# A change to a kernel

A Trainium2 kernel in raw Bass. Each change is traced through the code before it is run; then its result is given, and at the end why.

## The inputs

From the reference program:

~~~python
D_MODEL = 1024
BATCH = 1
SEQ = 256
DEPTH = 1
DEC_BATCH = 8
DEC_SEQ = 4
PAST_LEN = 2048
PAGE_SIZE = 128
N_META = 16
D_MIX = D_MODEL
D_A = 3 * D_MIX // 8
D_B = D_MIX // 4
D_C = D_MIX - D_A - D_B
N_BLK_A = 8
BLK_A = D_A // N_BLK_A
CONV_A = 4
RG_C = 8.0
CONV_B = 31
N_HEADS_C = 4
DV_C = D_C // N_HEADS_C
DK_C = DV_C // 2
D_QK_C = N_HEADS_C * DK_C
GATE_RANK = 16
GATE_TAU = 16.0
CHUNK_C = 64
D_IN = 2 * D_A + 2 * D_B + 2 * D_QK_C + 2 * D_C + GATE_RANK
N_EXPERTS = 32
TOP_K = 4
D_FF = D_MODEL
SWIGLU_LIMIT = 7.0
SWIGLU_ALPHA = 1.702
MOE_BLOCK = 128
DEEPNORM_ALPHA = (2 * DEPTH) ** 0.25
DEEPNORM_BETA = (8 * DEPTH) ** -0.25
LN_EPS = 1e-5
kernel_name = "hymba_rglru_conformer_gla_moe_step"
~~~

The reference program's inputs, by name, type and shape:

~~~text
x_prompt: float32 [1, 256, 1024]
x_sample: float32 [8, 4, 1024]
state_conv_a: float32 [1, 8, 3, 384]
state_rglru: float32 [1, 8, 384]
state_conv_b: float32 [1, 8, 30, 256]
state_gla: float32 [1, 8, 4, 48, 96]
meta_tokens: float32 [16, 1024]
ln0_g: float32 [1024]
ln0_b: float32 [1024]
w_in: float32 [1, 1024, 2448]
conv_a_w: float32 [1, 4, 384]
conv_a_b: float32 [1, 384]
w_rg: float32 [1, 8, 48, 48]
b_rg: float32 [1, 384]
w_ig: float32 [1, 8, 48, 48]
b_ig: float32 [1, 384]
lru_lambda: float32 [1, 384]
conv_b_w: float32 [1, 31, 256]
conv_b_b: float32 [1, 256]
ln_b_g: float32 [1, 256]
ln_b_b: float32 [1, 256]
w_gate2: float32 [1, 16, 192]
b_gate: float32 [1, 192]
gla_norm_g: float32 [1, 96]
w_out: float32 [1, 1024, 1024]
ln1_g: float32 [1, 1024]
ln1_b: float32 [1, 1024]
router_w: float32 [1, 1024, 32]
router_b: float32 [1, 32]
moe_w1: float32 [1, 32, 1024, 2048]
moe_b1: float32 [1, 32, 2048]
moe_w2: float32 [1, 32, 1024, 1024]
moe_b2: float32 [1, 32, 1024]
ln2_g: float32 [1, 1024]
ln2_b: float32 [1, 1024]
~~~

## The kernel

This version passes the check below. Parts that the changes do not touch are left out, as marked.

~~~python
from contextlib import ExitStack
import concourse.bass as bass
from concourse import mybir
from concourse.alu_op_type import AluOpType as ALU
F32 = mybir.dt.float32
I32 = mybir.dt.int32
U32 = mybir.dt.uint32
ACT = mybir.ActivationFunctionType
AX = mybir.AxisListType
P = 128
D = 1024
KT = D // P
SEQ, META = 256, 16
NSEQ, DSEQ = 8, 4
SAMP = NSEQ * DSEQ
TOUT = SEQ + SAMP
TALL = TOUT + META
T2 = SAMP + META
DA, DB, DC = 384, 256, 384
MA, MB, MC = DA // P, DB // P, DC // P
WA, WB = 4, 31
# ... lines 22 to 26 left out
NE, TOPK = 32, 4
DF = 1024
LIMIT, SALPHA = 7.0, 1.702
ALPHA = 2.0 ** 0.25
# ... lines 31 to 41 left out
GROUP = 4
SLOT = 2048
CAP = 64
# ... lines 45 to 50 stand in the diff
        "KT1", "ST0", "SC1e", "SC1o", "O2q", "O2s", "O1e", "O1o", "ST1", "OA", "OB", "MU", "W00", "W01", "VAR", "YC2",
        "YC0", "P2", "YC1", "W10", "W11", "P00", "P01", "H2", "LG2", "P10", "P11", "H0a", "H0b", "LG0",
        "H1a", "H1b", "LG1", "POS"]
J = {name: n for n, name in enumerate(JOBS)}
ST_OUT = 1 + 2 * NH + 4 + 1 + NSEQ
class Steps:
    def __init__(self, eng, own):
        self.eng, self.own, self.count, self.last = eng, own, {}, None
    def do(self, ins, sem=None):
        if isinstance(sem, tuple):
            ins.then_inc(sem[0], 1)
            self.last = sem
            return
        sem = self.own if sem is None else sem
        ins.then_inc(sem, 1)
        self.count[id(sem)] = self.count.get(id(sem), 0) + 1
        self.last = (sem, self.count[id(sem)])
    def settle(self):
        self.eng.wait_ge(*self.last)
    def then(self, ins, sem=None):
        self.do(ins, sem)
        self.settle()
def build_kernel(nc, x_prompt, x_sample, state_conv_a, state_rglru, state_conv_b, state_gla, meta_tokens, ln0_g, ln0_b,
                 w_in, conv_a_w, conv_a_b, w_rg, b_rg, w_ig, b_ig, lru_lambda, conv_b_w, conv_b_b, ln_b_g, ln_b_b,
                 w_gate2, b_gate, gla_norm_g, w_out, ln1_g, ln1_b, router_w, router_b, moe_w1, moe_b1, moe_w2, moe_b2,
                 ln2_g, ln2_b, y_prompt, y_sample, o_conv_a_p, o_rglru_p, o_conv_b_p, o_gla_p, o_conv_a_s, o_rglru_s,
                 o_conv_b_s, o_gla_s):
    with ExitStack() as ctx:
        def sb(name, shape, dt=F32):
            return ctx.enter_context(nc.sbuf_tensor(name, shape, dt))
        def sem(name):
            return ctx.enter_context(nc.semaphore(name))
        W_MEM = 44340
        ring = sb("ring", [P, W_MEM])
        xt = sb("xt", [P, 3, D])
        lnbc = sb("lnbc", [P, 2, D])
        hT = sb("hT", [P, KT, TALL])
        ident = sb("ident", [P, P])
        ones = sb("ones", [P, P])
# ... lines 90 to 94 left out
        rst = sb("rst", [P, 3, 2])
# ... lines 96 to 101 left out
        selx = sb("selx", [P, NE + 1])
# ... lines 103 to 106 left out
        def part(phase, *shape):
            n = 1
            for s in shape:
                n *= s
            a = top[phase]
            top[phase] = a + n
            assert top[phase] <= W_MEM, (phase, top[phase])
            v = ring[:, a:a + n]
            if len(shape) == 2:
                v = v.rearrange("p (a b) -> p a b", b=shape[1])
            if len(shape) == 3:
                v = v.rearrange("p (a b c) -> p a b c", b=shape[1], c=shape[2])
            return v
# ... lines 120 to 143 left out
        G = part("mixer", 2, TALL)
# ... lines 145 to 190 left out
        placed = {name: (c0, n) for name, c0, n in blocks}
# ... lines 192 to 197 left out
        assert off <= 10 * SLOT
        def freed_by(a, b):
            return max((job for x, y, job in spans if x < b and a < y), key=J.get)
# ... lines 201 to 206 stand in the diff
        putT = part("moe", 3 * P)
        eout = part("moe", 2, 512)
        g1 = part("moe", 512)
# ... lines 210 to 216 stand in the diff
        lg = part("moe", 3, NE)
        v8 = part("moe", 3, 8)
        i8 = part("moe", 3 * 8)
        i8u = i8.bitcast(U32).rearrange("p (a b) -> p a b", a=3)
        i8f = part("moe", 3, TOPK)
        e4 = part("moe", 3, TOPK)
        sm = part("moe", 3, 4)
        oh = part("moe", 3, TOPK * NE)
        ohg = part("moe", 3, TOPK * NE)
        M = part("moe", 3, NE)
        nmx = part("moe", 4)
        bank = [ctx.enter_context(nc.psum_tensor(f"bank{n}", [P, 512], F32)) for n in range(8)]
# ... lines 229 to 234 left out
        ld_ln = sem("ld_ln")
# ... lines 236 to 241 left out
        ld_moe = sem("ld_moe")
# ... lines 243 to 260 left out
        h1_ready = sem("h1_ready")
        top_ready, top_exp = sem("top_ready"), sem("top_exp")
        mask_ready, routed, y_started = sem("mask_ready"), sem("routed"), sem("y_started")
        gates_ready, counts_full = sem("gates_ready"), sem("counts_full")
        moe_consts, moe_cleared, ix_ready = sem("moe_consts"), sem("moe_cleared"), sem("ix_ready")
        ld_router = sem("ld_router")
        st_out, out_stored = sem("st_out"), sem("out_stored")
        pick_ready, bsel_ready, put_ready = sem("pick_ready"), sem("bsel_ready"), sem("put_ready")
        gather_full, xT_ready = sem("gather_full"), sem("xT_ready")
        g1_ready, l1_ready, t_done = sem("g1_ready"), sem("l1_ready"), sem("t_done")
        sg_ready, act_ready = sem("sg_ready"), sem("act_ready")
        actT_full, actT_ready = sem("actT_full"), sem("actT_ready")
        putT_full, putT_ready = sem("putT_full"), sem("putT_ready")
        out_ready = sem("out_ready")
# ... lines 275 to 280 stand in the diff
            eng.wait_ge(bank_read[J[job] % 8], J[job] // 8 + 1)
        def bk(job):
            return bank[J[job] % 8]
# ... lines 284 to 286 left out
        rows = [P, P, SAMP]
        rows0 = [P, P, T2]
        cols = [(0, P), (P, 2 * P), (2 * P, 2 * P + SAMP)]
        def head(h):
            return 64 * (h % 2), h // 2
        def w1_piece(e, s):
            return moe_w1[0, bass.ds(e, 1), s * P:(s + 1) * P, :].rearrange("a p c -> p (a c)")
        def w2_piece(e, s):
            r = (s - 8) * 2 * P
            return moe_w2[0, bass.ds(e, 1), r:r + 2 * P, :].rearrange("a (t p) c -> p (a t) c", p=P)
        @block.sync
        def _(sp):
            sp.dma_start(xt[:, 0, :], x_prompt[0, 0:P, :]).then_inc(ld_x[0], 16)
            sp.dma_start(xt[:, 1, :], x_prompt[0, P:2 * P, :]).then_inc(ld_x[1], 16)
            sp.dma_start(lnrow[0:8, :], ln0_g.rearrange("(k p) -> k p", p=P)).then_inc(ld_lncol, 16)
            sp.wait_ge(zeroed_x2, 1)
            sp.dma_start(xt[0:SAMP, 2, :], x_sample.rearrange("b t c -> (b t) c")).then_inc(ld_x[2], 16)
            sp.dma_start(xt[SAMP:T2, 2, :], meta_tokens).then_inc(ld_x[2], 16)
            def load_win(name):
                c0, n = placed[name]
                sp.dma_start(win[name], w_in[0, :, c0:c0 + n].rearrange("(k p) n -> p k n", p=P)).then_inc(ld_win[name], 16)
# ... lines 308 to 311 left out
            for n, a in enumerate((conv_a_b, b_rg, b_ig, lru_lambda)):
# ... lines 313 to 317 left out
            for n, a in enumerate((conv_b_b, ln_b_g, ln_b_b)):
# ... lines 319 to 323 left out
            sp.dma_start(lnbc[:, 0, :], ln0_g.rearrange("(a c) -> a c", a=1).to_broadcast([P, D])).then_inc(ld_ln, 16)
            sp.dma_start(lnbc[:, 1, :], ln0_b.rearrange("(a c) -> a c", a=1).to_broadcast([P, D])).then_inc(ld_ln, 16)
            sp.dma_start(wr[:, :, :], router_w[0].rearrange("(k p) e -> p k e", p=P)).then_inc(ld_router, 16)
            sp.dma_start(rb[:, :], router_b.to_broadcast([P, NE])).then_inc(ld_router, 16)
# ... lines 328 to 341 left out
            sp.dma_start(lnbc[:, 0, :], ln1_g.to_broadcast([P, D])).then_inc(ld_ln, 16)
            sp.dma_start(lnbc[:, 1, :], ln1_b.to_broadcast([P, D])).then_inc(ld_ln, 16)
            filled(sp, "YC1")
            sp.wait_ge(yb_ready, MB)
            sp.wait_ge(S0_decayed, 2)
            copied(sp, "ST1")
# ... lines 348 to 355 stand in the diff
                sp.dma_start(ring[:, s * SLOT:(s + 1) * SLOT].rearrange("p (t c) -> p t c", t=2),
                             moe_w2[0, 0, (s - 8) * 2 * P:(s - 7) * 2 * P, :].rearrange("(t p) c -> p t c", p=P)
                             ).then_inc(w_full[s], 16)
# ... lines 359 to 364 stand in the diff
                        continue
                    ei = e + i if isinstance(e, int) else sp.snap(e + i)
                    for c in range(PIECES):
# ... lines 368 to 372 left out
                        dst = ring[:, s * SLOT:(s + 1) * SLOT]
                        if c >= 8:
                            dst = dst.rearrange("p (t c) -> p t c", t=2)
                        sp.wait_ge(w_used, PIECES * n + k - SLOTS + 1)
                        sp.dma_start(dst, src).then_inc(w_full[s], 16)
# ... lines 378 to 381 left out
            n_pass = sp.value_load(npass[0:1, 0:1], min_val=1, max_val=PASSES)
            with sp.If(n_pass > 1):
                with sp.Fori(1, n_pass) as r:
                    with sp.Fori(0, NE // GROUP) as g:
# ... lines 386 to 394 stand in the diff
            st = Steps(pool, pool_step)
            st.do(pool.memset(xt[:, 2, :], 0.0), zeroed_x2)
            st.do(pool.memset(ident[:, :], 0.0))
            st.do(pool.memset(ones[:, :], 1.0))
            st.do(pool.memset(bg[:, :], 0.0), cleared)
            st.then(pool.memset(wg2[:, :], 0.0))
            st.then(pool.affine_select(out=ident[:, :], in_=ident[:, :], compare_op=ALU.not_equal, fill=1.0, base=0,
# ... lines 402 to 414 left out
            for g, w in enumerate((w_rg, w_ig)):
# ... lines 416 to 426 left out
            pool.dma_start(gnorm[:, :], gla_norm_g[0:1, :].to_broadcast([P, DV])).then_inc(ld_gnorm, 16)
# ... lines 428 to 445 left out
            st.then(pool.memset(valid[:, 2:3], 0.0))
            st.do(pool.memset(valid[0:SAMP, 2:3], 1.0), moe_consts)
# ... lines 448 to 455 stand in the diff
                for half in ("X%da" % t, "X%db" % t) if t < 2 else ("X2",):
                    filled(pool, half)
                n = rows0[t]
                st.then(pool.tensor_tensor(xt[0:n, t, :], xt[0:n, t, :], lnbc[0:n, 0, :], ALU.mult))
                st.do(pool.tensor_tensor(xt[0:n, t, :], xt[0:n, t, :], lnbc[0:n, 1, :], ALU.add), h0_ready)
# ... lines 461 to 480 left out
            for t in range(3):
                r4 = (r_sb[:, t, :] if t < 2 else r2[0:SAMP, :]).rearrange("p (h e) -> p h e", e=DV)
                st.do(pool.tensor_tensor(r4, r4, g4[0:rows[t]].to_broadcast([rows[t], NH, DV]), ALU.mult), rg_ready)
            filled(pool, "O2q")
            pool.wait_ge(eg_ready, 1)
            def values_by_sequence(p):
                for q in range(2):
                    h = 2 * p + q
                    st.do(pool.tensor_tensor(vm[0:SAMP, q, :, :],
                                             v_sb[0:SAMP, 2, h * DV:(h + 1) * DV].unsqueeze(1).to_broadcast([SAMP, NSEQ, DV]),
                                             sseq[:, :].unsqueeze(2).to_broadcast([SAMP, NSEQ, DV]), ALU.mult),
                          vm_ready if q else None)
            values_by_sequence(0)
            for p in range(2):
                st.do(pool.tensor_tensor(S0[:, p, :, :], S0[:, p, :, :], eg[:, p, 2:].unsqueeze(2).to_broadcast([P, NSEQ, DV]),
# ... lines 496 to 514 left out
                pool.dma_start(o_conv_b_s[0, n, WB - 1 - DSEQ:WB - 1, :], packOB[r:r + DSEQ, :]).then_inc(st_out, 16)
            pool.wait_ge(st_out, 16 * ST_OUT)
            filled(pool, "YC1")
# ... lines 518 to 533 stand in the diff
            def root(t, i, k):
                n = rows0[t]
                if k:
                    n = rows[t]
                act.wait_ge(var_ready, 3 * k + i + 1)
                st.do(act.activation(rst[0:n, t, 0:1], rst[0:n, t, 0:1], ACT.Sqrt), std_ready)
            for t in range(3):
# ... lines 541 to 543 left out
                st.do(act.activation(xt[0:n, t, :], xt[0:n, t, :], ACT.Identity, bias=rst[0:n, t, 1:2], scale=rst[0:n, t, 0:1]),
                      xhat_ready)
            copied(act, "LNC")
            for job, t, k0 in (("X0a", 0, 0), ("X1a", 1, 0)):
                filled(act, job)
                for k in range(4):
                    st.do(act.activation(hT[:, k0 + k, cols[t][0]:cols[t][1]], bk(job)[:, k * P:(k + 1) * P], ACT.Identity,
                                         bias=lncol[:, 8 + k0 + k:9 + k0 + k], scale=lncol[:, k0 + k:k0 + k + 1]),
                          read_of(job) if k == 3 else None)
            filled(act, "Z")
            st.do(act.activation(zT[0:RANK, :], bk("Z")[0:RANK, 0:TALL], ACT.Copy), read_of("Z"))
            filled(act, "Q0")
            st.do(act.activation(q_sb[:, 0, :], bk("Q0")[:, 0:TOUT], ACT.Copy, scale=DK ** -0.5), read_of("Q0"))
# ... lines 557 to 559 left out
            st.then(act.activation(E[0], E[0], ACT.Exp, scale=-1.0))
            st.do(act.activation(E[0], E[0], ACT.Ln, bias=1.0), softplus_done)
            act.wait_ge(lam_in, 1)
            st.then(act.activation(cneg[:, 2, :], cneg[:, 2, :], ACT.Exp, scale=-1.0))
            st.do(act.activation(cneg[:, 2, :], cneg[:, 2, :], ACT.Ln, bias=1.0), lam_exp)
            filled(act, "Q1")
            st.do(act.activation(q_sb[:, 1, :], bk("Q1")[:, 0:TOUT], ACT.Copy, scale=DK ** -0.5), read_of("Q1"))
            for p in range(2):
                filled(act, f"K{p}")
                st.do(act.activation(k_sb[:, p, :], bk(f"K{p}")[:, 0:TALL], ACT.Copy), read_of(f"K{p}"))
# ... lines 570 to 572 left out
            for n in range(4):
                a, m = divmod(n, 2)
                st.do(act.activation(uS[:, m, 4 * a:4 * a + 4, 0:WB - 1], v[:, a, m, :, :], ACT.Copy),
                      read_of("SS") if n == 3 else None)
            for m in range(MA):
                b = bk(f"XA{m}")
                filled(act, f"XA{m}")
                st.do(act.activation(xaP[:, m, WA - 1:WA - 1 + META], b[:, TOUT:TALL], ACT.Copy))
                st.do(act.activation(xaP[:, m, WA - 1 + META:], b[:, 0:SEQ], ACT.Copy))
                st.do(act.activation(xaS[:, m, :, WA - 1:], b[:, SEQ:TOUT].rearrange("p (s t) -> p s t", t=DSEQ), ACT.Copy),
# ... lines 583 to 585 left out
            def exps(e, sign, biased, bias0, whole):
                for p in range(2):
                    for n, (c0, c1) in enumerate(biased):
                        st.do(act.activation(e[:, p, c0:c1], G[:, p, c0:c1], ACT.Exp, bias=gcol[:, p, bias0 + n:bias0 + n + 1],
                                             scale=sign * it))
                st.do(act.activation(e[:, :, whole[0]:whole[1]], G[:, :, whole[0]:whole[1]] if whole[2] is None else whole[2],
                                     ACT.Exp, scale=sign * it if whole[2] is None else it), exp_ready)
# ... lines 593 to 595 left out
            st.do(act.activation(E[0][:, :, 0:TOUT], G[:, :, 0:TOUT], ACT.Exp, scale=it), exp_ready)
            st.do(act.activation(eg[:, :, 0:2], G[:, :, P - 1:2 * P:P], ACT.Exp, scale=it))
            st.do(act.activation(eg[:, :, 2:], G[:, :, SEQ + DSEQ - 1:TOUT:DSEQ], ACT.Exp, scale=it), eg_ready)
            act.wait_ge(exp_used, 2)
            exps(E[1], -1.0, cols[0:2] + [(TOUT, TALL)], 4, (SEQ, TOUT, gl[:, :, SEQ:TOUT]))
            for m in range(MB):
# ... lines 602 to 608 stand in the diff
            st.do(act.activation(v_sb[:, 0, :], bk("V0")[:, 0:DC], ACT.Copy), read_of("V0"))
            for g, dst in (("RG", ra), ("IG", iu)):
                for m in range(MA):
                    filled(act, f"{g}{m}")
                    c = 5 if g == "RG" else 6
                    st.do(act.activation(dst[:, m, :], bk(f"{g}{m}")[:, 0:TALL], ACT.Sigmoid, bias=colA[:, m, c:c + 1]),
                          read_of(f"{g}{m}"))
            filled(act, "V1")
            st.do(act.activation(v_sb[:, 1, :], bk("V1")[:, 0:DC], ACT.Copy), read_of("V1"))
            act.wait_ge(lam_ready, 1)
            st.settle()
            for m in range(MA):
                st.do(act.activation(tsq[:, m, :], ra[:, m, :], ACT.Tanh, scale=cneg[:, 1, m:m + 1]))
            st.settle()
            for m in range(MA):
                st.do(act.activation(ra[:, m, :], ra[:, m, :], ACT.Exp, scale=cneg[:, 0, m:m + 1]), a_ready)
# ... lines 625 to 629 left out
            def transposed_o(t):
                filled(act, f"YC{t}")
                st.do(act.activation(yT[:, MA + MB:, cols[t][0]:cols[t][1]],
                                     bk(f"YC{t}")[:, 0:MC * P].rearrange("p (k c) -> p k c", c=P)[:, :, 0:rows[t]], ACT.Copy),
# ... lines 634 to 636 left out
            for t in range(2):
                filled(act, f"R{t}")
                st.do(act.activation(r_sb[0:rows[t], t, :], bk(f"R{t}")[0:rows[t], 0:DC], ACT.Silu), read_of(f"R{t}"))
            filled(act, "O2q")
            for o in range(2):
                st.do(act.activation(o_sb[0:SAMP, 2, :].rearrange("p (a b e) -> p a b e", b=2, e=DV)[:, :, o, :],
                                     bk("O2q")[o * SAMP:(o + 1) * SAMP, 0:2 * DV].rearrange("p (a e) -> p a e", a=2), ACT.Copy),
                      read_of("O2q") if o else None)
            for job, dst, n, w in (("OA", packOA, 36, DA), ("OB", packOB, 62, DB)):
                filled(act, job)
                st.do(act.activation(dst, bk(job)[0:n, 0:w], ACT.Copy), read_of(job))
# ... lines 648 to 656 left out
            for m in range(MB):
                st.do(act.activation(yT[:, MA + m, 0:TOUT], uc[:, m, :], ACT.Silu, scale=colB[:, m, WB + 1:WB + 2],
                                     bias=colB[:, m, WB + 2:WB + 3]), yb_ready)
# ... lines 660 to 662 left out
            st.do(act.activation(p2[0:SAMP, 0:512], bk("P2")[0:SAMP, :], ACT.Copy))
            st.do(act.activation(p2[0:SAMP, 512:D], bk("P2")[64:64 + SAMP, :], ACT.Copy), read_of("P2"))
            def transposed_h(job, t, k0, nk):
                filled(act, job)
                w = rows[t]
                st.do(act.activation(hT[:, k0:k0 + nk, cols[t][0]:cols[t][1]],
                                     bk(job)[:, 0:nk * w].rearrange("p (k c) -> p k c", c=w), ACT.Copy), read_of(job))
            def exp_top(n, t):
                act.wait_ge(top_ready, n + 1)
                st.do(act.activation(e4[:, t, :], v8[:, t, 0:TOPK], ACT.Exp, bias=sm[:, t, 0:1]), top_exp)
# ... lines 673 to 676 left out
            transposed_h("H0b", 0, 4, 4)
            root(1, 2, 1)
            transposed_h("H1a", 1, 0, 4)
# ... lines 680 to 689 stand in the diff
                with act.Fori(0, NE // GROUP) as g:
                    for q in range(2):
                        pi = r * PAIRS + 2 * g + q
                        for j in range(2):
                            n = 2 * pi + j
                            act.wait_ge(g1_ready, n + 1)
                            act.activation(sg[:, :], g1[:, :], ACT.Sigmoid, scale=SALPHA).then_inc(sg_ready, 1)
                            act.wait_ge(actT_full, n + 1)
                            act.activation(actT[:, :, :], bank[3][:, :].rearrange("p (k c) -> p k c", c=P), ACT.Copy
                                           ).then_inc(actT_ready, 1)
                            if j == 1:
                                act.wait_ge(putT_full, pi + 2)
                                act.activation(putT[:, :], bank[3][:, 0:3 * P], ACT.Copy).then_inc(putT_ready, 1)
                            act.wait_ge(w_used, PIECES * n + PIECES)
                            for h in range(2):
                                act.activation(eout[64 * j:64 * j + 64, h, :], bank[4][64 * h:64 * h + 64, :], ACT.Copy
# ... lines 706 to 713 stand in the diff
        def _(dve):
            st = Steps(dve, dve_step)
            def row_stats(src, t, n, signal):
                for c in range(2):
                    st.do(dve.bn_stats(stat[0:n, t, c, :], src[0:n, t, c * 512:(c + 1) * 512]))
                st.settle()
                st.then(dve.bn_aggr(mv[0:n, t, :], stat[0:n, t, :, :].rearrange("p a b -> p (a b)")))
                st.do(dve.tensor_scalar(rst[0:n, t, 0:1], mv[0:n, t, 1:2], EPS, None, ALU.add), var_ready)
                dve.wait_ge(std_ready, st.count[id(var_ready)])
                st.then(dve.reciprocal(rst[0:n, t, 0:1], rst[0:n, t, 0:1]))
                st.do(dve.scalar_tensor_tensor(rst[0:n, t, 1:2], mv[0:n, t, 0:1], -1.0, rst[0:n, t, 0:1], ALU.mult, ALU.mult),
                      signal)
            def layer_norm(src, t, n, signal):
                for c in range(2):
                    st.do(dve.bn_stats(stat[0:n, t, c, :], src[0:n, t, c * 512:(c + 1) * 512]))
                st.settle()
                st.then(dve.bn_aggr(mv[0:n, t, :], stat[0:n, t, :, :].rearrange("p a b -> p (a b)")))
                st.do(dve.tensor_scalar(rst[0:n, t, 0:1], mv[0:n, t, 1:2], EPS, None, ALU.add), var_ready)
                st.do(dve.scalar_tensor_tensor(src[0:n, t, :], src[0:n, t, :], mv[0:n, t, 0:1], lnbc[0:n, 0, :],
                                               ALU.subtract, ALU.mult))
                dve.wait_ge(std_ready, st.count[id(var_ready)])
                st.then(dve.reciprocal(rst[0:n, t, 0:1], rst[0:n, t, 0:1]))
                st.do(dve.scalar_tensor_tensor(src[0:n, t, :], src[0:n, t, :], rst[0:n, t, 0:1], lnbc[0:n, 1, :],
                                               ALU.mult, ALU.add), signal)
            st.do(dve.memset(rsq[:, :, :], 1.0))
            for t in range(3):
                dve.wait_ge(ld_x[t], 16 if t < 2 else 32)
                row_stats(xt, t, rows0[t], ln0_stats)
            filled(dve, "LNC")
            st.then(dve.tensor_copy(lncol[:, :], bk("LNC")[:, 0:16]), read_of("LNC"))
            def scaled(job, t, k0, nk, w):
                filled(dve, job)
                c0 = cols[t][0]
# ... lines 747 to 775 left out
            for p in range(2):
                last = G[:, p, SEQ + DSEQ - 1:TOUT:DSEQ]
# ... lines 778 to 868 left out
            def scores_out(c):
                for par, o in (("e", 0), ("o", 1)):
                    job = f"SC{c}{par}"
                    filled(dve, job)
                    if c < 2:
                        dst = sc[:, o::2, :]
                        src = bk(job)[:, 0:2 * P].rearrange("p (a b) -> p a b", a=2)
                        msk = upper[:, :].unsqueeze(1).to_broadcast([P, 2, P])
                    else:
                        dst = sc2[0:SAMP, o::2, :]
# ... lines 879 to 958 left out
            st.do(dve.tensor_tensor(uc[:, :, :], uc[:, :, :], brst[:, :].unsqueeze(1).to_broadcast([P, MB, TOUT]), ALU.mult),
# ... lines 960 to 964 left out
            def ln1(i, t):
                n = rows[t]
                dve.wait_ge(h0_ready, t + 1)
                if t == 2:
                    copied(dve, "P2")
                    st.do(dve.scalar_tensor_tensor(xt[0:n, t, :], xt[0:n, t, :], ALPHA, p2[0:n, :], ALU.mult, ALU.add))
                else:
                    for c in range(2):
                        job, w = f"P{t}{c}", slice(c * 512, (c + 1) * 512)
                        filled(dve, job)
                        st.do(dve.scalar_tensor_tensor(xt[0:n, t, w], xt[0:n, t, w], ALPHA, bk(job)[0:n, :], ALU.mult, ALU.add),
                              read_of(job))
                st.settle()
                dve.wait_ge(ld_ln, 64)
                layer_norm(xt, t, n, h1_ready)
            def top(t):
                n = rows[t]
                filled(dve, f"LG{t}")
                st.then(dve.tensor_tensor(lg[0:n, t, :], bk(f"LG{t}")[0:n, 0:NE], rb[0:n, :], ALU.add), read_of(f"LG{t}"))
# ... lines 984 to 987 left out
                st.then(dve.tensor_tensor(oh[:, t, :].rearrange("p (k e) -> p k e", e=NE),
                                          io32[:, :].unsqueeze(1).to_broadcast([P, TOPK, NE]),
                                          i8f[:, t, :].unsqueeze(2).to_broadcast([P, TOPK, NE]), ALU.is_equal))
# ... lines 991 to 1001 stand in the diff
            ln1(2, 1)
            top(0)
            top(1)
            def make_pick(m):
                for j in range(2):
                    for t in range(3):
                        ins = dve.tensor_scalar(pick[:, t, j * CAP:(j + 1) * CAP], io64[:, :], posm[:, t, bass.ds(m + j, 1)], None,
                                                ALU.is_equal)
                ins.then_inc(pick_ready, 1)
# ... lines 1011 to 1021 stand in the diff
            st.then(dve.tensor_tensor(e4[:, :, :], e4[:, :, :], sm[:, :, 2:3].to_broadcast([P, 3, TOPK]), ALU.mult))
            st.then(dve.tensor_tensor(ohg.rearrange("p t (k e) -> p (t k) e", e=NE), oh.rearrange("p t (k e) -> p (t k) e", e=NE),
                                      e4.rearrange("p t k -> p (t k)").unsqueeze(2).to_broadcast([P, 3 * TOPK, NE]), ALU.mult))
            st.do(dve.tensor_reduce(gates[:, :, :], ohg.rearrange("p t (k e) -> p t e k", e=NE), AX.X, ALU.add), gates_ready)
            filled(dve, "POS")
            st.settle()
            place = ohg[:, 0, 0:3 * NE].rearrange("p (t e) -> p t e", e=NE)
            st.then(dve.tensor_tensor(place, bk("POS")[:, 0:3 * NE].rearrange("p (t e) -> p t e", e=NE), M[:, :, :], ALU.mult))
            for r in range(PASSES):
                st.do(dve.tensor_scalar(posm[:, :, r * NE:(r + 1) * NE], place, -1.0 - CAP * r, None, ALU.add))
                if r == 0:
                    st.settle()
                    make_pick(0)
            dve.wait_ge(counts_full, 1)
            st.then(dve.reduce_max(nmx[:, 0:1], bank[4][:, 0:NE], AX.X))
            for r in range(1, PASSES):
                st.do(dve.tensor_scalar(npass_f[:, r:r + 1], nmx[:, 0:1], float(CAP * r), None, ALU.is_gt))
            st.settle()
            st.then(dve.tensor_reduce(npass_f[:, 0:1], npass_f[:, 1:PASSES], AX.X, ALU.add))
            st.then(dve.tensor_scalar(npass_f[:, 0:1], npass_f[:, 0:1], 1.0, None, ALU.add))
# ... lines 1042 to 1044 left out
            dve.wait_ge(y_started, 1)
            n_pass = dve.value_load(npass[0:1, 0:1], min_val=1, max_val=PASSES)
            with dve.Fori(0, n_pass) as r:
                with dve.Fori(0, NE // GROUP) as g:
                    for q in range(2):
                        pi = r * PAIRS + 2 * g + q
                        dve.wait_ge(gather_full, 2 * pi + 2)
                        batch_out(q, 1)
                        make_pick(2 * pi + 2)
                        for j in range(2):
                            n, e = 2 * pi + j, GROUP * g + 2 * q + j
                            dve.wait_ge(w_used, PIECES * n + KT)
                            dve.tensor_scalar(g1[:, :], bank[0][:, :], LIMIT, None, ALU.min).then_inc(g1_ready, 1)
                            dve.tensor_scalar(l1[:, :], bank[1][:, :], LIMIT, -LIMIT, ALU.min, ALU.max).then_inc(l1_ready, 1)
                            dve.wait_ge(l1_ready, n + 1)
                            dve.scalar_tensor_tensor(l1[:, :], l1[:, :], 1.0, g1[:, :], ALU.add, ALU.mult).then_inc(t_done, 1)
# ... lines 1061 to 1063 left out
                            make_bsel(e + 1, 1 - j)
                            for t in range(3):
                                ins = dve.tensor_scalar(put[:, t, j * CAP:(j + 1) * CAP], io64[:, :], posm[:, t, bass.ds(n, 1)],
# ... lines 1067 to 1085 stand in the diff
                n = J[name]
                assert n == job.n, name
                job.n += 1
# ... lines 1089 to 1092 left out
            def chain(out, pairs):
                for n, (a, b) in enumerate(pairs):
                    ins = pe.matmul(out, a, b, start=n == 0, stop=n == len(pairs) - 1)
                return ins
            def transposes(parts):
                for out, src, k in parts:
                    ins = pe.transpose(out, src, ident[0:k, 0:k])
# ... lines 1100 to 1103 left out
            def x_job(name, t, k0, nk, w):
                pe.wait_ge(xhat_ready, t + 1)
                job(name, lambda b: transposes([(b[:, k * w:(k + 1) * w], xt[0:w, t, (k0 + k) * P:(k0 + k + 1) * P], w)
# ... lines 1107 to 1125 left out
            def project_rows(name, t, c):
                c0 = cols[t][0]
# ... lines 1128 to 1183 left out
            def scores_jobs(c):
                c0, c1 = cols[c]
# ... lines 1186 to 1193 left out
            def outputs_jobs(c):
                c0, c1 = cols[c]
# ... lines 1196 to 1279 left out
            def emit_p2(b):
                order = [k for k in range(KT) if not MA <= k < MA + MB] + list(range(MA, MA + MB))
                for i, k in enumerate(order):
# ... lines 1283 to 1296 left out
            def h_job(name, t, k0, nk, n_ready):
                pe.wait_ge(h1_ready, n_ready)
                w = rows[t]
                job(name, lambda b: transposes([(b[:, k * w:(k + 1) * w], xt[0:w, t, (k0 + k) * P:(k0 + k + 1) * P], w)
                                                for k in range(nk)]))
            def logits_job(t, *parts):
                def emit(b):
                    for k in range(KT):
                        if k % (KT // len(parts)) == 0:
                            copied(pe, parts[k * len(parts) // KT])
                        ins = pe.matmul(b[0:rows[t], 0:NE], hT[:, k, cols[t][0]:cols[t][1]], wr[:, k, :],
                                        start=k == 0, stop=k == KT - 1)
                    return ins
# ... lines 1310 to 1318 stand in the diff
            logits_job(2, "H2")
            p_jobs(1)
            h_job("H0a", 0, 0, 4, 2)
            h_job("H0b", 0, 4, 4, 2)
# ... lines 1323 to 1329 stand in the diff
            h_job("H1b", 1, 4, 4, 3)
            logits_job(1, "H1a", "H1b")
            def places(b):
                for i, t in enumerate(TILES):
                    for u in TILES[:i]:
                        pe.matmul(b[:, t * NE:(t + 1) * NE], ones[:, :], M[:, u, :], start=u == TILES[0], stop=False)
# ... lines 1336 to 1342 left out
            for t in range(3):
                ins = pe.matmul(bank[4][:, 0:NE], ones[:, :], M[:, t, :], start=t == 0, stop=t == 2)
            ins.then_inc(counts_full, 1)
            def gather(half):
                for k in range(4 * half, 4 * half + 4):
                    out = bank[(2, 5)[k // 4]][:, (k % 4) * 2 * CAP:(k % 4 + 1) * 2 * CAP]
# ... lines 1349 to 1361 stand in the diff
            for t in range(3):
                ins = pe.transpose(bank[3][0:NE, t * P:(t + 1) * P], gates[:, t, :], ident[:, :])
            ins.then_inc(putT_full, 1)
            pe.wait_ge(routed, 1)
            n_pass = pe.value_load(npass[0:1, 0:1], min_val=1, max_val=PASSES)
            with pe.Fori(0, n_pass) as r:
                with pe.Fori(0, NE // GROUP) as g:
                    uses = (r * (NE // GROUP) + g) * (GROUP * PIECES // SLOTS)
                    for q in range(2):
                        pi = r * PAIRS + 2 * g + q
                        for j in range(2):
                            n = 2 * pi + j
# ... lines 1374 to 1377 left out
                            for k in range(KT):
                                if j == 0 and k == 3:
                                    gather(1)
                                if j == 0 and k % 4 == 0:
                                    pe.wait_ge(xT_ready, 2 * pi + 1 + k // 4)
                                at_ = slot_of(k)
                                for b in range(2):
                                    for h in range(2):
                                        c = at_ + (2 * b + h) * 512
                                        ins = pe.matmul(bank[b][64 * h:64 * h + 64, :], xT[:, q, k, j * CAP:(j + 1) * CAP],
                                                        ring[:, c:c + 512], start=False, stop=k == KT - 1)
# ... lines 1389 to 1403 stand in the diff
                                for t in range(3):
                                    ins = pe.transpose(bank[3][:, t * P:(t + 1) * P], put[:, t, :], ident[:, :])
# ... lines 1406 to 1413 stand in the diff
                                    c = at_ + k % 2 * D + h * 512
                                    a = actT[:, k % 4, (k // 4) * CAP:(k // 4 + 1) * CAP]
                                    ins = pe.matmul(bank[4][64 * h:64 * h + 64, :], a, ring[:, c:c + 512],
# ... lines 1417 to 1427 stand in the diff
        "moe_b1", "moe_w2", "moe_b2", "ln2_g", "ln2_b"]
_OUTS = [(1, SEQ, D), (NSEQ, DSEQ, D), (1, 1, WA - 1, DA), (1, 1, DA), (1, 1, WB - 1, DB), (1, 1, NH, DK, DV),
         (1, NSEQ, WA - 1, DA), (1, NSEQ, DA), (1, NSEQ, WB - 1, DB), (1, NSEQ, NH, DK, DV)]
def kernel(**inputs):
# ... lines 1432 to 1440 left out
    for i, shape in enumerate(_OUTS):
# ... lines 1442 to 1445 left out
~~~

## The check

Each version is built for the chip and then run in the instruction-level simulator with its race detector on. The run must end, and the outputs must be finite and agree with the reference within bounds. A version can fail by a data race, a semaphore race, a deadlock, NaN or inf, wrong values, a read of memory that it has not written, or a refusal by the build. The simulator fills memory that was never written with NaN and refuses most reads of bytes that still belong to an earlier tile. The race detector takes semaphore waits and drains, with what follows from them, as order. Queue order serves between TensorE's matmuls and transposes, except in the row-tile case below; on another engine it does not order a compute instruction's write after an earlier compute instruction's read, whatever the distance. It also counts as data races, when nothing orders them, two engines on one PSUM bank and 32-partition quadrant, reads included; two matmuls from different row tiles of one tiling mode into one bank and quadrant; and two Pool instructions in which different Q7 cores both read or both write the same 16 partitions, the cores being counted from each operand's start partition. A wait on an engine's compute instruction covers its earlier compute instructions. Most reads of SBUF or PSUM bytes last written under another tensor's name are refused, padding included.

## Change 1, to the kernel above

~~~diff
--- before.py
+++ after.py
@@ -45,6 +45,9 @@
 PASSES = -(-TOUT // CAP)
 PAIRS = NE // 2
 TILES = (2, 0, 1)
+QD = D // 4
+NCOMB = 5
+COMB_BANK = (6, 7, 5, 2, 6)
 JOBS = ["LNC", "X0a", "X0b", "X1a", "X1b", "X2", "Z", "Q0", "G0", "G1", "Q1", "K0", "K1", "SA", "SB", "SS",
         "XA0", "XA1", "XA2", "GB0", "VB0", "GB1", "VB1", "VR2", "V0", "RG0", "RG1", "RG2", "IG0", "IG1", "IG2",
         "V1", "GA0", "GA1", "GA2", "KT2", "SC2e", "SC2o", "R0", "STM", "KT0", "SC0e", "SC0o", "R1", "O0e", "O0o",
@@ -201,6 +204,8 @@
         wout = ring[:, 8 * SLOT:12 * SLOT].rearrange("p (k n) -> p k n", n=D)
         p2 = ring[:, vm_at:vm_at + D]
         Y = part("moe", 3, D)
+        Yq = part("moe", QD)
+        lnq = part("moe", 2, QD)
         xT = hT.rearrange("p a b -> p (a b)")[:, 0:2 * KT * 2 * CAP].rearrange("p (q k c) -> p q k c", q=2, k=KT)
         pick = part("moe", 3, 2 * CAP)
         put = part("moe", 3, 2 * CAP)
@@ -210,7 +215,7 @@
         l1 = part("moe", 512)
         sg = part("moe", 512)
         actT = part("moe", 4, P)
-        b1_sb = part("moe", 2 * DF)
+        b1_sb = part("moe", 2, 512)
         bsel = part("moe", 2, CAP)
         posm = part("moe", 3, PASSES * NE + 2)
         gates = part("moe", 3, NE)
@@ -275,6 +280,7 @@
         comb_full, y_added = sem("comb_full"), sem("y_added")
         ln2_stats, y_hat = sem("ln2_stats"), sem("y_hat")
         y_done = [sem(f"y_done{t}") for t in range(3)]
+        ld_lnq = sem("ld_lnq")
         def filled(eng, job):
             eng.wait_ge(bank_full, J[job] + 1)
         def copied(eng, job):
@@ -348,8 +354,10 @@
             for s in range(PIECES, SLOTS):
                 sp.dma_start(ring[:, s * SLOT:(s + 1) * SLOT], moe_w1[0, 1, (s - PIECES) * P:(s - PIECES + 1) * P, :]
                              ).then_inc(w_full[s], 16)
-            sp.wait_ge(moe_cleared, 5)
-            sp.dma_start(b1_sb[0:NE, :], moe_b1[0]).then_inc(ld_moe, 16)
+            sp.wait_ge(moe_cleared, 4)
+            for b in range(2):
+                sp.dma_start(b1_sb[NE * b:NE * b + NE, :, :], moe_b1[0, :, b * DF:(b + 1) * DF].rearrange("e (h c) -> e h c", h=2)
+                             ).then_inc(ld_moe, 16)
             sp.dma_start(eout[0:NE, :, :], moe_b2[0].rearrange("e (h c) -> e h c", h=2)).then_inc(ld_moe, 16)
             filled(sp, "P11")
             for s in range(8, PIECES):
@@ -359,6 +367,10 @@
             sp.wait_ge(h1_ready, 3)
             sp.dma_start(lnbc[:, 0, :], ln2_g.to_broadcast([P, D])).then_inc(ld_ln, 16)
             sp.dma_start(lnbc[:, 1, :], ln2_b.to_broadcast([P, D])).then_inc(ld_ln, 16)
+            for q in range(4):
+                for i, v in enumerate((ln2_g, ln2_b)):
+                    sp.dma_start(lnq[SAMP * q:SAMP * q + SAMP, i, :], v[:, q * QD:(q + 1) * QD].to_broadcast([SAMP, QD])
+                                 ).then_inc(ld_lnq, 16)
             def load_group(e, n, first=0):
                 for i in range(GROUP):
                     if (i + 1) * PIECES <= first:
@@ -386,9 +398,13 @@
                         load_group(GROUP * g, NE * r + GROUP * g)
             for t in TILES:
                 sp.wait_ge(y_done[t], 1)
-                dst = y_prompt[0, t * P:(t + 1) * P, :] if t < 2 else y_sample.rearrange("b t c -> (b t) c")
-                sp.dma_start(dst, Y[0:rows[t], t, :]).then_inc(out_stored, 16)
-            sp.wait_ge(out_stored, 48)
+                if t < 2:
+                    sp.dma_start(y_prompt[0, t * P:(t + 1) * P, :], Y[:, t, :]).then_inc(out_stored, 16)
+                else:
+                    rows_out = y_sample.rearrange("b t c -> (b t) c")
+                    for q in range(4):
+                        sp.dma_start(rows_out[:, q * QD:(q + 1) * QD], Yq[SAMP * q:SAMP * q + SAMP, :]).then_inc(out_stored, 16)
+            sp.wait_ge(out_stored, 96)
             sp.wait_ge(st_out, 16 * ST_OUT)
         @block.gpsimd
         def _(pool):
@@ -448,8 +464,11 @@
             st.then(pool.iota(iraw[:, 0:CAP], pattern=[[1, CAP]], base=0, channel_multiplier=0))
             st.do(pool.tensor_copy(io64[:, :], iraw[:, 0:CAP]), moe_consts)
             st.do(pool.tensor_copy(io32[:, :], iraw[:, 0:NE]), moe_consts)
-            st.do(pool.tensor_copy(selx[:, 0:NE], ident[:, 0:NE]), moe_consts)
-            st.do(pool.tensor_copy(selx[:, NE:NE + 1], ident[:, 0:1]), moe_consts)
+            st.settle()
+            for b in range(2):
+                r = slice(NE * b, NE * b + NE)
+                st.then(pool.tensor_copy(selx[r, 0:NE], ident[r, NE * b:NE * b + NE]), moe_consts)
+                st.then(pool.tensor_copy(selx[r, NE:NE + 1], ident[r, NE * b:NE * b + 1]), moe_consts)
             pool.wait_ge(ld_ln, 32)
             for t in range(3):
                 pool.wait_ge(xhat_ready, t + 1)
@@ -518,16 +537,12 @@
             pool.wait_ge(h1_ready, 1)
             st.do(pool.memset(lg[:, 2, :], 0.0), moe_cleared)
             st.do(pool.memset(posm[:, :, PASSES * NE:], -1.0), moe_cleared)
-            st.do(pool.memset(b1_sb[:, :], 0.0), moe_cleared)
             st.do(pool.memset(eout[:, :, :], 0.0), moe_cleared)
             st.do(pool.memset(putT[:, :], 0.0), moe_cleared)
-            pool.wait_ge(h1_ready, 3)
-            st.do(pool.tensor_scalar(Y[:, 0:2, :], xt[:, 0:2, :], ALPHA, None, ALU.mult))
-            st.do(pool.tensor_scalar(Y[0:SAMP, 2, :], xt[0:SAMP, 2, :], ALPHA, None, ALU.mult), y_started)
-            pool.wait_ge(ld_ln, 96)
-            pool.wait_ge(y_hat, 1)
-            st.then(pool.tensor_tensor(Y[0:SAMP, 2, :], Y[0:SAMP, 2, :], lnbc[0:SAMP, 0, :], ALU.mult))
-            st.do(pool.tensor_tensor(Y[0:SAMP, 2, :], Y[0:SAMP, 2, :], lnbc[0:SAMP, 1, :], ALU.add), y_done[2])
+            pool.wait_ge(ld_lnq, 16 * 8)
+            pool.wait_ge(y_hat, 4)
+            st.then(pool.tensor_tensor(Yq[:, :], Yq[:, :], lnq[:, 0, :], ALU.mult))
+            st.do(pool.tensor_tensor(Yq[:, :], Yq[:, :], lnq[:, 1, :], ALU.add), y_done[2])
         @block.scalar
         def _(act):
             st = Steps(act, act_step)
@@ -602,7 +617,7 @@
                 filled(act, f"GB{m}")
                 st.do(act.activation(sgb[:, m, :], bk(f"GB{m}")[:, 0:TALL], ACT.Sigmoid), read_of(f"GB{m}"))
             filled(act, "VR2")
-            act.wait_ge(moe_consts, 5)
+            act.wait_ge(moe_consts, 7)
             st.do(act.activation(v_sb[0:T2, 2, :], bk("VR2")[0:T2, 0:DC], ACT.Copy))
             st.do(act.activation(r2[0:SAMP, :], bk("VR2")[64:64 + SAMP, 0:DC], ACT.Silu), read_of("VR2"))
             filled(act, "V0")
@@ -680,10 +695,13 @@
             transposed_h("H1b", 1, 4, 4)
             for n, t in enumerate(TILES):
                 exp_top(n, t)
+            for q in range(4):
+                st.do(act.activation(Yq[SAMP * q:SAMP * q + SAMP, :], xt[0:SAMP, 2, q * QD:(q + 1) * QD], ACT.Copy, scale=ALPHA))
+            st.do(act.activation(Y[:, 0:2, :], xt[:, 0:2, :], ACT.Copy, scale=ALPHA), y_started)
             act.wait_ge(routed, 1)
             n_pass = act.value_load(npass[0:1, 0:1], min_val=1, max_val=PASSES)
             act.wait_ge(putT_full, 1)
-            act.wait_ge(moe_cleared, 5)
+            act.wait_ge(moe_cleared, 4)
             act.activation(putT[0:NE, 0:2 * P], bank[3][0:NE, 0:2 * P], ACT.Copy).then_inc(out_ready, 1)
             act.activation(putT[0:NE, 2 * P:3 * P], bank[3][0:NE, 2 * P:3 * P], ACT.Copy).then_inc(putT_ready, 1)
             with act.Fori(0, n_pass) as r:
@@ -706,8 +724,9 @@
                                                ).then_inc(out_ready, 1)
             root(2, 0, 2)
             act.wait_ge(ln2_stats, 1)
-            act.activation(Y[0:SAMP, 2, :], Y[0:SAMP, 2, :], ACT.Identity, bias=rst[0:SAMP, 2, 1:2], scale=rst[0:SAMP, 2, 0:1]
-                           ).then_inc(y_hat, 1)
+            for q in range(4):
+                act.activation(Yq[SAMP * q:SAMP * q + SAMP, :], Y[0:SAMP, 2, q * QD:(q + 1) * QD], ACT.Identity,
+                               bias=rst[0:SAMP, 2, 1:2], scale=rst[0:SAMP, 2, 0:1]).then_inc(y_hat, 1)
             root(0, 1, 2)
             root(1, 2, 2)
         @block.vector
@@ -991,11 +1010,12 @@
                 st.then(dve.tensor_reduce(M[:, t, :], oh[:, t, :].rearrange("p (k e) -> p e k", e=NE), AX.X, ALU.add))
                 st.do(dve.tensor_scalar(M[:, t, :], M[:, t, :], valid[:, t:t + 1], None, ALU.mult), mask_ready)
             def make_bsel(e, j):
-                dve.tensor_scalar(bsel[:, j, :], ones[:, 0:CAP], selx[:, bass.ds(e, 1)], None, ALU.mult).then_inc(bsel_ready, 1)
+                dve.tensor_scalar(bsel[0:2 * NE, j, :], ones[0:2 * NE, 0:CAP], selx[0:2 * NE, bass.ds(e, 1)], None, ALU.mult
+                                  ).then_inc(bsel_ready, 1)
             ln1(0, 2)
             ln1(1, 0)
             dve.wait_ge(moe_cleared, 2)
-            dve.wait_ge(moe_consts, 5)
+            dve.wait_ge(moe_consts, 7)
             dve.wait_ge(ld_router, 32)
             make_bsel(0, 0)
             top(2)
@@ -1011,11 +1031,20 @@
             def batch_out(parity, b):
                 dve.tensor_copy(xT[:, parity, 4 * b:4 * b + 4, :], bank[(2, 5)[b]][:, :].rearrange("p (k c) -> p k c", c=2 * CAP)
                                 ).then_inc(xT_ready, 1)
-            def add_pair(q, n_before):
-                t, c = TILES[q // 2], q % 2
-                dst = Y[0:rows[t], t, c * 512:(c + 1) * 512]
-                dve.wait_ge(comb_full, n_before + q + 1)
-                dve.tensor_tensor(dst, dst, bank[6 + q % 2][0:rows[t], :], ALU.add).then_inc(y_added, 1)
+            def add_part(c, n_before):
+                dve.wait_ge(comb_full, n_before + c + 1)
+                if c == 0:
+                    dve.tensor_tensor(Yq[:, :], Yq[:, :], bank[COMB_BANK[0]][:, 0:QD], ALU.add).then_inc(y_added, 1)
+                    return
+                t, h = divmod(c - 1, 2)
+                dst = Y[:, t, h * 512:(h + 1) * 512]
+                dve.tensor_tensor(dst, dst, bank[COMB_BANK[c]][:, :], ALU.add).then_inc(y_added, 1)
+            def sample_rows(n_before):
+                dve.wait_ge(comb_full, n_before + 1)
+                for q in range(4):
+                    r = slice(SAMP * q, SAMP * q + SAMP)
+                    ins = dve.tensor_tensor(Y[0:SAMP, 2, q * QD:(q + 1) * QD], Yq[r, :], bank[COMB_BANK[0]][r, 0:QD], ALU.add)
+                ins.then_inc(y_added, 1)
             dve.wait_ge(top_exp, 3)
             st.then(dve.tensor_reduce(sm[:, :, 1], e4[:, :, :], AX.X, ALU.add))
             st.then(dve.reciprocal(sm[:, :, 2], sm[:, :, 1]))
@@ -1067,19 +1096,20 @@
                                                         gates[:, t, bass.ds(e, 1)], ALU.is_equal, ALU.mult)
                             ins.then_inc(put_ready, 1)
                             if j == 0:
-                                for c in range(6):
-                                    add_pair(c, 6 * pi)
+                                for c in range(NCOMB):
+                                    add_part(c, NCOMB * pi)
                         dve.wait_ge(gather_full, 2 * pi + 3)
                         batch_out(1 - q, 0)
             dve.wait_ge(ld_ln, 96)
-            for i, t in enumerate(TILES):
-                for c in range(2):
-                    add_pair(2 * i + c, n_pass * (6 * PAIRS))
-                dve.wait_ge(y_added, n_pass * (6 * PAIRS) + 2 * i + 2)
-                if t == 2:
-                    row_stats(Y, t, rows[t], ln2_stats)
-                else:
-                    layer_norm(Y, t, rows[t], y_done[t])
+            last = n_pass * (NCOMB * PAIRS)
+            sample_rows(last)
+            dve.wait_ge(y_added, last + 1)
+            row_stats(Y, 2, SAMP, ln2_stats)
+            for t in range(2):
+                for c in (2 * t + 1, 2 * t + 2):
+                    add_part(c, last)
+                dve.wait_ge(y_added, last + 2 * t + 3)
+                layer_norm(Y, t, P, y_done[t])
         @block.tensor
         def _(pe):
             def job(name, emit):
@@ -1310,9 +1340,10 @@
                 job(f"LG{t}", emit)
             def biases(j):
                 for b in range(2):
+                    e0 = NE * b
                     for h in range(2):
-                        c = (2 * b + h) * 512
-                        pe.matmul(bank[b][64 * h:64 * h + 64, :], bsel[:, j, :], b1_sb[:, c:c + 512], start=True, stop=False)
+                        pe.matmul(bank[b][64 * h:64 * h + 64, :], bsel[e0:e0 + NE, j, :], b1_sb[e0:e0 + NE, h, :],
+                                  start=True, stop=False)
             p_jobs(0)
             pe.wait_ge(ld_router, 32)
             h_job("H2", 2, 0, 8, 1)
@@ -1323,7 +1354,7 @@
             logits_job(0, "H0a", "H0b")
             copied(pe, "P11")
             copied(pe, "H0a")
-            pe.wait_ge(ld_moe, 32)
+            pe.wait_ge(ld_moe, 48)
             pe.wait_ge(bsel_ready, 1)
             biases(0)
             h_job("H1a", 1, 0, 4, 3)
@@ -1349,13 +1380,18 @@
                     for t in range(3):
                         ins = pe.matmul(out, xt[:, t, k * P:(k + 1) * P], pick[:, t, :], start=t == 0, stop=t == 2)
                 ins.then_inc(gather_full, 1)
-            def combine(pi, c0, c1):
-                for c in range(c0, c1):
-                    t, h = TILES[c // 2], c % 2
-                    if c >= 2:
-                        pe.wait_ge(y_added, 6 * pi + c - 1)
-                    pe.matmul(bank[6 + c % 2][0:rows[t], :], putT[:, t * P:t * P + rows[t]], eout[:, h, :],
-                              start=True, stop=True).then_inc(comb_full, 1)
+            def combine(pi, c):
+                out = bank[COMB_BANK[c]]
+                if c == 0:
+                    for q in range(4):
+                        ins = pe.matmul(out[SAMP * q:SAMP * q + SAMP, 0:QD], putT[:, 2 * P:2 * P + SAMP],
+                                        eout[:, q // 2, (q % 2) * QD:(q % 2 + 1) * QD], start=True, stop=True)
+                    ins.then_inc(comb_full, 1)
+                    return
+                t, h = divmod(c - 1, 2)
+                if c == NCOMB - 1:
+                    pe.wait_ge(y_added, NCOMB * pi + 1)
+                pe.matmul(out[:, :], putT[:, t * P:(t + 1) * P], eout[:, h, :], start=True, stop=True).then_inc(comb_full, 1)
             pe.wait_ge(pick_ready, 1)
             gather(0)
             pe.wait_ge(gates_ready, 1)
@@ -1389,15 +1425,19 @@
                                 ins.then_inc(w_used, 1)
                             if j == 1:
                                 pe.wait_ge(pick_ready, pi + 2)
+                                pe.wait_ge(y_added, NCOMB * pi + 4)
                                 gather(0)
                             else:
                                 pe.wait_ge(putT_ready, pi + 1)
                                 pe.wait_ge(out_ready, 4 * pi + 1)
-                                combine(pi, 0, 2)
+                                for c in range(NCOMB - 1):
+                                    combine(pi, c)
                             pe.wait_ge(act_ready, n + 1)
                             for k in range(4):
                                 ins = pe.transpose(bank[3][:, k * P:(k + 1) * P], l1[:, k * P:(k + 1) * P], ident[:, :])
                             ins.then_inc(actT_full, 1)
+                            pe.wait_ge(bsel_ready, n + 2)
+                            biases(1 - j)
                             pe.wait_ge(actT_ready, n + 1)
                             if j == 1:
                                 pe.wait_ge(put_ready, n + 1)
@@ -1406,8 +1446,8 @@
                                 ins.then_inc(putT_full, 1)
                                 pe.wait_ge(out_ready, 2 * n + 1)
                             for k in range(KT):
-                                if j == 0 and k in (4, 6):
-                                    combine(pi, k - 2, k)
+                                if j == 0 and k == 6:
+                                    combine(pi, NCOMB - 1)
                                 if k % 2 == 0:
                                     at_ = slot_of(8 + k // 2)
                                 for h in range(2):
@@ -1417,11 +1457,10 @@
                                                     start=k == 0, stop=k == KT - 1)
                                 if k % 2 == 1:
                                     ins.then_inc(w_used, 1)
-                            pe.wait_ge(bsel_ready, n + 2)
-                            biases(1 - j)
             pe.wait_ge(putT_ready, n_pass * PAIRS + 1)
             pe.wait_ge(out_ready, n_pass * (4 * PAIRS) + 1)
-            combine(n_pass * PAIRS, 0, 6)
+            for c in range(NCOMB):
+                combine(n_pass * PAIRS, c)
 _INS = ["x_prompt", "x_sample", "state_conv_a", "state_rglru", "state_conv_b", "state_gla", "meta_tokens", "ln0_g", "ln0_b",
         "w_in", "conv_a_w", "conv_a_b", "w_rg", "b_rg", "w_ig", "b_ig", "lru_lambda", "conv_b_w", "conv_b_b", "ln_b_g",
         "ln_b_b", "w_gate2", "b_gate", "gla_norm_g", "w_out", "ln1_g", "ln1_b", "router_w", "router_b", "moe_w1",
~~~

### Trace

1. The diff, in order.
 - Constants: `QD = 256`, `NCOMB = 5`, `COMB_BANK = (6, 7, 5, 2, 6)`.
 - Ring: `Yq` [P, 256] and `lnq` [P, 2, 256] are added; `b1_sb` goes from 2048 to 1024 columns.
 - Semaphore `ld_lnq` is added.
 - Sync: the wait on `moe_cleared` goes from 5 to 4, `b1_sb` takes two DMAs, eight `lnq` loads appear, and the sample output is stored as four quarters.
 - Pool: `selx` covers 64 partitions, one memset goes, the scaling of Y leaves Pool, and the last affine runs on `Yq`.
 - Scalar: `moe_consts` goes to 7; it scales `Yq` and `Y`; `y_hat` counts 4.
 - Vector: `make_bsel` works on 64 rows; `add_part` and `sample_rows` replace `add_pair`; the tail is rewritten.
 - Tensor: `biases` contracts 32 rows and moves earlier; `combine` has five parts on banks 6, 7, 5, 2, 6; one `y_added` wait precedes `gather(0)`.

2. Space: +256 + 512 − 1024 = −256 columns, so "moe" shrinks. Offsets after `Y` move, and the mixer buffers under them are in left-out lines; the printed lines show no overlap.

3. Counts. `moe_cleared` now comes from lg, posm, eout and putT: 4, and the waits are 4, 4 and 2. `moe_consts`: valid, io64, io32 and four `selx` copies make 7, matching both waits. `ld_moe`: two `b1_sb` loads plus eout make 48. `ld_lnq`: 8 × 16. `out_stored`: 2 × 16 + 4 × 16 = 96. All agree.

4. Is anything in `b1_sb` or `selx` read unwritten? `biases` reads partitions 0–31 for b = 0 and 32–63 for b = 1; both are loaded, and `bsel[0:2*NE]` is written from `selx[0:2*NE]`. Column e of `selx` holds a one at row e and at row 32 + e, and column 32 repeats expert 0. Rows 64 and up are never read.

5. Row tiles in `biases`: b = 0 contracts partitions 0–31 into bank 0, b = 1 partitions 32–63 into bank 1. Different row tiles meet different banks. The later K = 128 matmuls into the same banks use another tiling mode, and queue order serves there.

6. Are banks 0 and 1 free when `biases(1 - j)` runs early? It waits `bsel_ready, n + 2`. Vector reads bank 0 into `g1` and bank 1 into `l1` for expert n, waits `l1_ready, n + 1`, and only then calls `make_bsel(e + 1, 1 - j)`. With n = 0, `bsel_ready` = 2 follows both reads, so the wait covers them. The slot `bsel[:, 1 - j]` was last read at expert n − 2, which `w_used, PIECES * n + KT` covers.

7. `Yq` start. Scalar writes four 32-partition blocks after `exp_top`, whose `top_ready` waits follow the Vector layer norms. `y_started` rides on the later `Y` copy, and Vector waits for it before adding. The order holds. `Y[:, 2, :]` is first written by `sample_rows`, before `row_stats`, with `y_added >= last + 1` between.

8. `combine(pi, 0)` puts q at partitions 32q, reading eout columns 256q to 256q + 255. Each `start=True` clears only its own quadrant of bank 6, as the Trainium skill's PSUM page gives the zero region. Part 4 reuses bank 6 after `y_added >= 5*pi + 1`, which is the read of part 0.

9. Bank reuse between pairs, pi = 0 to 1. Part 0 of pair 1 writes bank 6; was part 4 of pair 0 read? Vector does all five `add_part` calls in j = 0 before its j = 1 work, and the tensor engine waits `bsel_ready, n + 2` with n = 1, increased after them. Closed.

10. Banks 5 and 2 are shared with `gather`. In pair pi, part 2 on bank 5 follows the wait `xT_ready >= 2*pi + 2` at k = 4, so `batch_out(q, 1)` has read the bank. Part 3 on bank 2 follows `xT_ready >= 2*pi + 1` at k = 0. In the other direction, `gather(0)` for the next pair waits `y_added >= 5*pi + 4`, so part 3 has been read; part 2 is covered too before the next `gather(1)`. Inside the loops both directions close.

11. Does the loop deadlock? In j = 0 the tensor engine issues parts 0–3 and then needs `act_ready` and `bsel_ready`, which Vector gives before its adds. Part 4 needs only the first add. The j = 1 wait for 5*pi + 4 needs adds whose `comb_full` was already given. No cycle appears.

12. The tail after the loops. Take n_pass = 1, so the last pair is pi = 15, n = 31 at j = 1. The tensor engine still calls `gather(0)` there, filling bank 2 and bringing `gather_full` to 33. Vector ends the pair with `dve.wait_ge(gather_full, 2*pi+3)` and `batch_out(1 - q, 0)`, a `tensor_copy` out of all of bank 2 that sets `xT_ready` to 33. Then comes the final `combine(16, c)` for c = 0 to 4. Part 3 writes all partitions of bank 2 with `start=True`. Which wait puts that write after the copy?

13. The tensor waits from that `gather(0)` on, one by one; those on `w_full` are left out here, as they count loads that Sync starts after a wait on `w_used`.
 - `act_ready, 32` and `bsel_ready, 33`: the latter rides on `make_bsel`, before the copy on Vector; the line for `act_ready` is left out, but its increment for n = 31 belongs to the j loop or Scalar's work there, not to the copy after it.
 - `put_ready, 32`: given at the end of the j loop, still before `batch_out`.
 - `actT_ready`, `out_ready` 63 and 65, `putT_ready` 17: Scalar increments, and Scalar waits there on `g1_ready`, `actT_full`, `putT_full` and `w_used`, none raised after the copy.
 - In the final `combine`, only c = 4 waits on `y_added`, and c = 3 is issued before it.
 - `xT_ready >= 33` is waited on only at the top of a following pair, which does not exist.

14. Did the earlier form have this hazard? Its final parts used banks 6 and 7 only, so the unused last copy from bank 2 met no writer. Moving part 3 to bank 2 brings in the new pair of accesses. Parts 0–2 in the tail are clear: bank 5 was last read by `batch_out(q, 1)` in that pair, covered at k = 4, and banks 6 and 7 are covered as in step 9.

15. Forecast: the tail write of part 3 into bank 2 by TensorE and the Vector read of bank 2 by the last `batch_out` have no order either way, on the same bank and all quadrants. The Trainium skill's PSUM page says the hardware does not arbitrate such a meeting. Timing may usually separate them, but the detector counts waits, not timing, so a data race should be reported on every run. Other places closed; only the moved offsets over unseen mixer buffers stay open. A data race is the likely first failure.

Verdict before the run: it fails with a data race (chance of passing: 6 in 100).

### Result

The version failed with a data race.

~~~text
PsumBankConflict: PSUM bank conflict (core 0): PE WRITE(bank2) and the earlier DVE READ(bank2) both use PSUM bank 2, partitions 0-31, and nothing orders them: the earlier instruction is DVE instruction #767 and engine PE is only synchronized with DVE instructions through #766.
Prior Instruction I-2454 : DVE TensorCopy wait:S[gather_full]>=R[DVE_tmp_2451] out=[dt.float32@hT_set:[[2432, 128], [1, 512]]] in=[dt.float32@bank2_set:[[512, 128], [1, 512]]]  update:S[xT_ready]++1
Current Instruction I-3631 :  PE Matmult out=[dt.float32@bank2_set:[[512, 128], [1, 512]]] in=[dt.float32@ring_set+37760:[[44340, 128], [1, 512]], dt.float32@ring_set+37504:[[44340, 128], [1, 128]]] start_tensor_calc=True stop_tensor_calc=True tile_size=(128, 128) tile_position=(0, 0)  update:S[comb_full]++1
~~~

## Trying a fix

Steps 12 to 15 of the trace found this fault: the Vector read is the last `batch_out(1 - q, 0)` out of `bank2`, with its `xT_ready` increment, and the TensorE write is part 3 of the final `combine`. A repair can put that write after the increment numbered `2 * n_pass * PAIRS + 1`.

~~~diff
--- before.py
+++ after.py
@@ -1460,4 +1460,5 @@
             pe.wait_ge(putT_ready, n_pass * PAIRS + 1)
             pe.wait_ge(out_ready, n_pass * (4 * PAIRS) + 1)
+            pe.wait_ge(xT_ready, n_pass * (2 * PAIRS) + 1)
             for c in range(NCOMB):
                 combine(n_pass * PAIRS, c)
~~~

The top of a pair waits for `2 * pi + 1`; with `pi` at `n_pass * PAIRS` this gives the new count, 33 for one pass, which only the last copy can complete. That copy needs `gather_full` 33, given before the new wait, so no cycle arises. Banks 5, 6 and 7 are already covered. The remaining risk is a second fault that the first one hid, such as the moved ring offsets over mixer buffers. Chance of passing: 86 in 100.

The patched version passed the check.

The run confirms the added order in the simulator; the patched version was not run on a chip. The patch cures the fault, since the write of part 3 now follows the last copy's own increment. It asks for slightly more order than needed: parts 0 to 2, on banks 6, 7 and 5, now also wait for that copy. The wait could stand just before part 3.

## Why change 1 failed

The Trainium skill's PSUM page gives the rule: TensorE and Vector on one bank and quadrant at the same time raise `PSUM_COLLISION`, and the hardware does not arbitrate. Before the change the final `combine` wrote banks 6 and 7 only, so the last prefetch copy needed no wait after it.

On a chip the failing version would be exposed whenever the two accesses overlap in time; that was not run.

The trace in hindsight. The forecast of a data race was right, and steps 12 and 13 decided it. One detail of step 14 is false: the last read of bank 5 in that pair is not `batch_out(q, 1)` but the later `add_part(2, ...)` in j = 0. It is covered by the wait `y_added >= 5*pi + 4` before `gather(0)`, not by the wait at k = 4. The conclusion that part 2 is clear in the tail stands. Step 13 rests in part on the left-out `act_ready` line, and the message bears it out. Step 2 left the moved ring offsets open; the patched version keeps the same layout, so its pass settles that doubt for the simulator.

To carry over. When a change gives a PSUM bank a second use, check the code after the loop too: a prefetch that the last trip still makes may have a reader on another engine whose completion was awaited only by a next trip that never comes.
